# A change to a kernel

A Trainium2 kernel in raw Bass. Each change is traced through the code before it is run; then its result is given, and at the end why.

## The inputs

From the reference program:

~~~python
D_MODEL = 1024
BATCH = 1
SEQ = 512
DEPTH = 1
DEC_BATCH = 8
DEC_SEQ = 1
PAST_LEN = 4096
PAGE_SIZE = 128
D_A = D_MODEL
D_B = D_MODEL
D_C = D_MODEL
K_A = 3
K_B = 31
CHUNK = 128
C_GROUPS = 8
C_HEAD = D_C // C_GROUPS
N_BRANCH = 3
SPLIT_WIDTHS = (D_A, D_A, D_A, D_B, D_B, D_C, D_C, N_BRANCH * D_MODEL)
D_IN_TOTAL = 3 * D_A + 2 * D_B + 2 * D_C + N_BRANCH * D_MODEL
N_EXPERTS = 16
N_EXPERT_GROUPS = 4
EXPERTS_PER_GROUP = N_EXPERTS // N_EXPERT_GROUPS
TOP_K = 2
D_EXPERT = D_MODEL // 2
ALPHA = (2 * DEPTH) ** 0.25
BETA = (8 * DEPTH) ** -0.25
LN_EPS = 1e-5
kernel_name = 'parallel_conv_chunkmlp_moe_decode_step'
_drawn_inputs = setup_inputs
def setup_inputs(seed: int = 0) -> dict:
    key = jax.random.key(seed)
    ks = iter(jax.random.split(key, 40))
    f32 = jnp.float32
    def nrm(shape, scale):
        return jax.random.normal(next(ks), shape, f32) * scale
    return {
        'x_prompt': nrm((BATCH, SEQ, D_MODEL), 1.0),
        'x_sample': nrm((DEC_BATCH, DEC_SEQ, D_MODEL), 1.0),
        'state_conv_a': nrm((DEPTH, DEC_BATCH, K_A - 1, D_A), 1.0),
        'state_conv_b': nrm((DEPTH, DEC_BATCH, K_B - 1, D_B), 1.0),
        'w_in': nrm((DEPTH, D_MODEL, D_IN_TOTAL), D_MODEL ** -0.5),
        'conv_a_w': nrm((DEPTH, K_A, D_A), K_A ** -0.5),
        'w_a_out': nrm((DEPTH, D_A, D_MODEL), BETA * D_A ** -0.5),
        'conv_b_w': nrm((DEPTH, K_B, D_B), K_B ** -0.5),
        'conv_b_bias': nrm((DEPTH, D_B), 0.02),
        'norm_b_g': 1.0 + nrm((DEPTH, D_B), 0.1),
        'norm_b_b': nrm((DEPTH, D_B), 0.02),
        'w_b_out': nrm((DEPTH, D_B, D_MODEL), BETA * D_B ** -0.5),
        'v_norm_g': 1.0 + nrm((DEPTH, D_C), 0.1),
        'v_norm_b': nrm((DEPTH, D_C), 0.02),
        'w_spatial': nrm((DEPTH, C_GROUPS, CHUNK, CHUNK), CHUNK ** -0.5),
        'b_spatial': 1.0 + nrm((DEPTH, C_GROUPS, CHUNK), 0.1),
        'w_c_out': nrm((DEPTH, D_C, D_MODEL), BETA * D_C ** -0.5),
        'w_o': nrm((DEPTH, D_MODEL, D_MODEL), BETA * D_MODEL ** -0.5),
        'ln1_g': 1.0 + nrm((DEPTH, D_MODEL), 0.1),
        'ln1_b': nrm((DEPTH, D_MODEL), 0.02),
        'router_w': nrm((D_MODEL, N_EXPERTS), D_MODEL ** -0.5),
        'router_b': nrm((N_EXPERTS,), 0.01),
        'expert_w_gate': nrm((DEPTH, N_EXPERTS, D_MODEL, D_EXPERT), D_MODEL ** -0.5),
        'expert_w_up': nrm((DEPTH, N_EXPERTS, D_MODEL, D_EXPERT), D_MODEL ** -0.5),
        'expert_w_down': nrm((DEPTH, N_EXPERTS, D_EXPERT, D_MODEL), BETA * D_EXPERT ** -0.5),
        'ln2_g': 1.0 + nrm((DEPTH, D_MODEL), 0.1),
        'ln2_b': nrm((DEPTH, D_MODEL), 0.02),
    }
def setup_inputs(seed=0):
    import zlib
    import numpy as np
    out = dict(_drawn_inputs(seed))
    spreads = {}
    factors = {'norm_b_b': 8.0, 'v_norm_b': 2.778, 'ln2_b': 2.816, 'conv_b_bias': 3.829}
    for name, (base, spread) in spreads.items():
        noise = np.random.default_rng([zlib.crc32(name.encode()), seed]).standard_normal(out[name].shape)
        drawn = base * np.exp(spread * noise) if base else spread * noise
        out[name] = __import__('jax').numpy.asarray(drawn.astype(out[name].dtype))
    for name, factor in factors.items():
        out[name] = (out[name] * factor).astype(out[name].dtype)
    return out
~~~

## The kernel

This version passes the check below. Parts that the changes do not touch are left out, as marked.

~~~python
from contextlib import ExitStack
import concourse.bass as bass
from concourse import mybir
F32 = mybir.dt.float32
F32R = mybir.dt.float32r
BF16 = mybir.dt.bfloat16
I32 = mybir.dt.int32
ALU = mybir.AluOpType
ACT = mybir.ActivationFunctionType
AX = mybir.AxisListType
P = 128
D = 1024
KB = D // P
TP, TS = 512, 8
T = TP + TS
HALF = T // 2
NTB = 5
KA, KC = 3, 31
E, EF = 16, 512
FB = EF // P
GROUPS, PER_GROUP = 4, 4
C = 96
PASSES = -(-T // C)
ALPHA = 2.0 ** 0.25
# ... lines 25 to 27 left out
NROWS = R_STA + 2 * TS
# ... lines 29 to 32 left out
N_GB = N_GC + 2 * KB
N_WO = N_GB + 2 * KB
N_END = N_WO + KB
ROUNDS = [("rows", 1), ("xs", 0), ("sb0", 1), ("sb1", 0), ("ws0", 1), ("ws1", 0),
# ... lines 37 to 41 left out
DONE = {name: i + 1 for i, (name, _) in enumerate(ROUNDS)}
TILE = dict(ROUNDS)
BEFORE = {name: next((n for n, t in reversed(ROUNDS[:i]) if t == tile), None) for i, (name, tile) in enumerate(ROUNDS)}
class Tally:
    def __init__(self, eng, sem, start=0):
        self.eng, self.sem, self.base, self.n, self.var = eng, sem, start, 0, None
# ... lines 48 to 53 left out
    def wait(self, lag=0):
        self.eng.wait_ge(self.sem, self.value(lag))
    def enter(self, i, per):
        self.outer, self.per, self.var, self.n0 = self.n, per, i * per, self.n
# ... lines 58 to 65 left out
def build(nc, x_prompt, x_sample, state_conv_a, state_conv_b, w_in, conv_a_w, w_a_out, conv_b_w, conv_b_bias,
# ... lines 67 to 69 left out
    h_rows = nc.dram_tensor("h_rows", (T, D), F32, kind="Internal").ap()
    y_rows = nc.dram_tensor("y_rows", (PASSES * E * C, D), F32, kind="Internal").ap()
# ... lines 72 to 79 left out
    with ExitStack() as ctx:
# ... lines 81 to 90 left out
        def place(name, where, shape, dt=F32, plus=0):
            return nc.alloc_sbuf_tensor_at(name, shape, dt, offset=at[where] + plus)
# ... lines 93 to 98 left out
        def sem(name):
            return ctx.enter_context(nc.semaphore(name))
        p_hi, p_lo = place("p_hi", "P_HI", [P, KB, T], F32R), place("p_lo", "P_LO", [P, KB, T], F32R)
        q_hi, q_lo = place("q_hi", "Q_HI", [P, KB, T], F32R), place("q_lo", "Q_LO", [P, KB, T], F32R)
        x_hi, x_lo = place("x_hi", "X_HI", [P, KB, T], F32R), place("x_lo", "X_LO", [P, KB, T], F32R)
        cb = place("cb", "CB", [P, KB, T])
        v = place("v", "V", [P, KB, T])
        m = place("m", "M", [P, KB, T])
# ... lines 107 to 113 stand in the diff
        w_lo = place("w_lo", "RING", [P, 2, KB, P], F32R, plus=4 * D * 4)
        x_tok = place("x_tok", "V", [P, 4, D])
        rows = place("rows", "M", [NROWS, D])
        xs_tok = place("xs_tok", "M", [TS, D], plus=D * 4)
# ... lines 118 to 137 stand in the diff
        acc_b = sb("acc_b", [P, T])
        acc_a = sb("acc_a", [P, T])
# ... lines 140 to 143 left out
        ident = sb("ident", [P, P])
# ... lines 145 to 154 left out
        rw = sb("rw", [P, KB, E])
# ... lines 156 to 158 left out
        id_cols = sb("id_cols", [P, NTB, 2], BF16)
# ... lines 160 to 162 left out
        g_m1, g_m2, g_t, g_best = (sb(f"g{i}", [P, NTB, GROUPS]) for i in range(4))
        s_max, s_sum, s_w1, s_w2, s_ps, s_t, s_slot = (sb(f"s{i}", [P, NTB]) for i in range(7))
# ... lines 165 to 171 stand in the diff
        pr = [ctx.enter_context(nc.psum_tensor(f"pr{i}", [P, 2, 512], F32)) for i in range(2)]
        work = [ctx.enter_context(nc.psum_tensor(f"work{i}", [P, 2, 512], F32)) for i in range(2)]
        x_in, rows_in, states_in, spatial_in, late_in = (sem(n) for n in ("x_in", "rows_in", "states_in", "spatial_in", "late_in"))
# ... lines 175 to 177 left out
        w_rounded = sem("w_rounded")
        w_split = sem("w_split")
        proj_done = sem("proj_done")
        evacuated = sem("evacuated")
        gated = sem("gated")
        round_done = sem("round_done")
        dve_chain = sem("dve_chain")
        setup_done = sem("setup_done")
        summed = sem("summed")
        h_centred, h_white, sq_h_ready = sem("h_centred"), sem("h_white"), sem("sq_h_ready")
        centred = sem("centred")
        std_ready = sem("std_ready")
        std_used = sem("std_used")
        v_ready = sem("v_ready")
# ... lines 192 to 195 left out
        a_split, b_split, c_split, merged_split = sem("a_split"), sem("b_split"), sem("c_split"), sem("merged_split")
        conv_done = sem("conv_done")
# ... lines 198 to 204 stand in the diff
        logits_ready, exp_ready = sem("logits_ready"), sem("exp_ready")
        mb_ready = sem("mb_ready")
# ... lines 207 to 212 stand in the diff
        y_read = sem("y_read")
        var_ready, std2_ready, scale_ready, normed, fin_ready, fin_g = (sem(n) for n in ("var_ready", "std2_ready", "scale_ready", "normed", "fin_ready", "fin_g"))
        fin_out = [sem("fin_out0"), sem("fin_out1")]
# ... lines 216 to 229 stand in the diff
                "ws0": (setup_done, 4), "ws1": (setup_done, 5), "meanV": (centred, 1), "varV": (std_ready, 1),
                "meanB": (centred, 2), "varB": (std_ready, 2), "meanH": (h_centred, KB), "varH": (std_ready, 3),
# ... lines 232 to 242 left out
        def _(sp):
# ... lines 244 to 250 stand in the diff
                for r, role in enumerate((B_GATE, B_VAL, C_V, A_CG, A_H, A_BG)):
# ... lines 252 to 266 left out
            singles(N_WO, o_v, 0)
            def expert_load(ps, s, e, which):
# ... lines 269 to 321 stand in the diff
                sp.wait_ge(fin_ready, b + 1)
                dst = y_prompt[0, b * P:(b + 1) * P, :] if b < 4 else y_sample[:, 0, :]
                sp.dma_start(dst, fin[0:n, b % 2, :]).then_inc(fin_out[b % 2], 16)
# ... lines 325 to 327 left out
            sp.wait_ge(states_out, 32)
# ... lines 329 to 335 stand in the diff
                               pattern=[[-1, P]], channel_multiplier=1).then_inc(const_ready, 1)
            pool.memset(mean_w[:], 1.0 / D)
            pool.memset(eps_t[:], EPS).then_inc(const_ready, 1)
            pool.wait_ge(spatial_in, 48)
# ... lines 340 to 347 stand in the diff
            chain.inc(pool.memset(tri[:], 1.0))
            pool.memset(ones_b[:], 1.0)
            chain.wait()
# ... lines 351 to 355 left out
            pool.iota(c4[:].rearrange("p b (g i) -> p (b g) i", i=PER_GROUP), pattern=[[0, NTB * GROUPS], [-1, PER_GROUP]],
                      base=PER_GROUP, channel_multiplier=0, allow_small_or_imprecise_dtypes=True).then_inc(const_ready, 1)
# ... lines 358 to 364 stand in the diff
                for e in range(E):
                    t = e + n0
# ... lines 367 to 374 stand in the diff
                pool.wait_ge(y_read, 1)
                pool.wait_ge(slots_ready, 2)
                def fetch(b):
                    n = P if b < 4 else TS
                    for dst, slot in ((y_a, slot_a), (y_b, slot_b)):
                        pool.indirect_dma_start(out=dst[0:n, b % 2, :], out_offset=None, in_=table,
                                                in_offset=bass.IndirectOffsetOnAxis(ap=slot[0:n, b:b + 1], axis=0)).then_inc(y_in[b % 2], 16)
                fetch(0)
                fetch(1)
                for b in range(NTB):
                    n = P if b < 4 else TS
                    pool.wait_ge(normed, b + 1)
                    pool.tensor_tensor(fin[0:n, b % 2, :], fin[0:n, b % 2, :], ln2_rows[0:n, 0, :], ALU.mult).then_inc(fin_g, 1)
                    if b + 2 < NTB:
# ... lines 389 to 395 stand in the diff
            with pool.Else():
                finish(y_rows[0:E * C, :])
        @block.scalar
        def _(act):
            act.sem_inc(evacuated, 2)
# ... lines 401 to 406 left out
            act.dma_start(bs[:], b_spatial[0].partition_broadcast(P)).then_inc(spatial_in, 16)
            with nc.allow_non_contiguous_dma(reason="one weight per group"):
                act.dma_start(w00[:].unsqueeze(2), w_spatial[0, :, 0, 0:1].partition_broadcast(P)).then_inc(spatial_in, 16)
            act.dma_start(rw[:], router_w.rearrange("(k p) e -> p k e", p=P)).then_inc(late_in, 16)
            act.dma_start(rb[:], router_b.partition_broadcast(P)).then_inc(late_in, 16)
# ... lines 412 to 418 stand in the diff
            def halves(ap):
                return ap.rearrange("p (h t) -> p h t", h=2)
            for j in range(KB):
                act.wait_ge(x_turned, j + 1)
                act.activation(x_hi[:, j, 0:TP], pr[j // 2 % 2][:, j % 2, :], ACT.Copy).then_inc(x_rounded, 1)
            act.wait_ge(round_done, DONE["xs"])
            act.activation(x_hi[:, :, TP:T], work[TILE["xs"]][:, 0, 0:KB * TS].rearrange("p (k s) -> p k s", s=TS),
                           ACT.Copy).then_inc(x_rounded, 1)
# ... lines 427 to 429 left out
            with act.Fori(0, KB) as j:
                for r, (out, func, g) in enumerate(((halves(ev[0][:]), ACT.Sigmoid, 1), (halves(ev[1][:]), ACT.Copy, 1),
# ... lines 432 to 437 left out
                    else:
                        act.wait_ge(gated, j * 3 + g)
# ... lines 440 to 477 left out
            for c in range(4):
                act.wait_ge(round_done, DONE[f"vt{c}"])
                act.activation(vt[:, c, :].rearrange("p (h t) -> p h t", h=2), work[TILE[f"vt{c}"]][:], ACT.Copy).then_inc(vt_ready, 1)
            for i, (name, k) in enumerate((("tailB", 38), ("tailA", 10), ("tailV", 8))):
                act.wait_ge(round_done, DONE[name])
                act.activation(tails[0:k, i, :].rearrange("p (h t) -> p h t", h=2), work[TILE[name]][0:k], ACT.Copy).then_inc(tails_ready, 1)
# ... lines 484 to 493 left out
            for k in range(KB):
                act.wait_ge(h_centred, k + 1)
                act.activation(sq_h[:, k, :], m[:, k, :], ACT.Square).then_inc(sq_h_ready, 1)
            root("varH", 2)
            for k in range(KB):
# ... lines 499 to 541 stand in the diff
            for b in range(NTB):
                n = P if b < 4 else TS
# ... lines 544 to 552 left out
        def _(pe):
            pe.sem_inc(proj_done, 2)
# ... lines 555 to 565 left out
            mm.then_inc(round_done, 1)
            for k in range(KB):
                mm = pe.transpose(work[0][:, 0, k * TS:(k + 1) * TS], xs_tok[:, k * P:(k + 1) * P], ident[0:TS, 0:TS])
            mm.then_inc(round_done, 1)
            pe.wait_ge(states_in, 16)
            for i in range(2):
                work_wait(pe, f"sb{i}")
                for k in range(4 * i, 4 * i + 4):
                    for b in range(2):
                        q = (k - 4 * i)
                        mm = pe.transpose(work[TILE[f"sb{i}"]][:, q // 2, q % 2 * 240 + b * 120:q % 2 * 240 + b * 120 + 120],
                                          sb_tok[:, b, k * P:(k + 1) * P], ident[0:120, 0:120])
                mm.then_inc(round_done, 1)
            pe.wait_ge(spatial_masked, 1)
            for i in range(2):
                work_wait(pe, f"ws{i}")
                for g in range(4):
                    mm = pe.transpose(work[TILE[f"ws{i}"]][:, 0, g * P:(g + 1) * P], ws_nat[:, 4 * i + g, :], ident[:])
# ... lines 584 to 592 stand in the diff
                                           start=(k == 0 and w is w_hi and x is hi), stop=(k == KB - 1 and w is w_lo))
                mm.then_inc(proj_done, 1)
            def mean(name, z):
                work_wait(pe, name)
                for h in range(2):
                    mm = pe.matmul(work[TILE[name]][:, h, 0:HALF], mean_w[:], z[:, h * HALF:(h + 1) * HALF], start=True, stop=True)
                mm.then_inc(round_done, 1)
# ... lines 600 to 602 left out
            def pairs(n0, count, hi, lo, ready):
                with pe.Fori(0, count) as o:
                    project(0, o * 2 + n0, x_hi, x_lo)
                    pe.wait_ge(ready, KB)
# ... lines 607 to 636 left out
            for q in range(4):
# ... lines 638 to 643 left out
                mm.then_inc(round_done, 1)
# ... lines 645 to 647 left out
            pe.wait_ge(merged_split, KB)
            singles(N_WO, q_hi, q_lo)
            pe.wait_ge(summed, 5)
            mean("meanH", sums)
            work_wait(pe, "varH")
            for k in range(KB):
                pe.wait_ge(sq_h_ready, k + 1)
                for h in range(2):
                    mm = pe.matmul(work[TILE["varH"]][:, h, 0:HALF], mean_w[:], sq_h[:, k, h * HALF:(h + 1) * HALF],
# ... lines 657 to 669 stand in the diff
                work_wait(pe, f"ht{b}")
                for k in range(KB):
                    mm = pe.transpose(work[TILE[f"ht{b}"]][0:n, k // 4, k % 4 * P:(k % 4 + 1) * P], m[:, k, b * P:b * P + n], ident[:])
                mm.then_inc(round_done, 1)
# ... lines 674 to 676 left out
            for b in range(NTB):
                mm = pe.matmul(work[0][:, 0, b * E:(b + 1) * E], tri[:], mb[:, b, :], start=True, stop=(b == 0))
                for c in range(b):
                    mm = pe.matmul(work[0][:, 0, b * E:(b + 1) * E], ones_b[:], mb[:, c, :], start=False, stop=(c == b - 1))
# ... lines 681 to 737 stand in the diff
        @block.vector
        def _(dve):
            chain = Tally(dve, dve_chain)
            last = [chain]
            def do(ins, tally=chain):
                tally.inc(ins)
                last[0] = tally
            def settle():
                last[0].wait()
# ... lines 747 to 753 stand in the diff
            to_var, to_scale, to_fin = (Tally(dve, s) for s in (var_ready, scale_ready, fin_ready))
            def col(k, r):
                return par[:, bass.ds(k * NROWS + r, 1)]
            def blk(t, k, a=0, b=T):
                return t[:, bass.ds(k, 1), a:b].rearrange("p o t -> p (o t)")
# ... lines 759 to 767 left out
            dve.wait_ge(round_done, DONE["rows"])
            do(dve.tensor_copy(par[:], work[1][:, 0, 0:KB * NROWS]), to(setup_done))
            for i in range(2):
                dve.wait_ge(round_done, DONE[f"sb{i}"])
# ... lines 772 to 850 left out
            def merge(n0, o, b, how):
                dve.wait_ge(evacuated, o * 2 + (n0 + 1 + 3))
                gate, prod = ev[2 * b], ev[2 * b + 1]
# ... lines 854 to 857 left out
                settle()
                do(dve.tensor_tensor(blk(m, o), blk(m, o), gate[:], ALU.add), gates)
# ... lines 860 to 865 stand in the diff
                do(dve.tensor_tensor(lo, z, hi.bitcast(F32), ALU.subtract), tally)
            merge(N_GA, 0, 0, "first")
# ... lines 868 to 896 left out
            for i in range(KB):
# ... lines 898 to 901 left out
                gates.wait()
# ... lines 903 to 905 left out
            with dve.Fori(0, KB // 2) as i:
                for t, n in looped:
                    t.enter(i, n)
                for b in range(2):
# ... lines 910 to 913 left out
                    settle()
                    split(blk(cb, o), blk(p_hi, o), blk(p_lo, o), to(b_split))
# ... lines 916 to 922 stand in the diff
                for b in range(2):
                    merge(N_GB, i * 2 + b, b, "last")
                    settle()
                for t, _ in looped:
# ... lines 927 to 937 stand in the diff
                mk = m[:, k, :].rearrange("p (h t) -> p h t", h=2)
# ... lines 939 to 948 left out
            def step(ins, tally=chain):
                do(ins, tally)
                settle()
            step(dve.memset(probs[:], 0.0))
            dve.wait_ge(late_in, 32)
            dve.wait_ge(round_done, DONE["logits"])
# ... lines 955 to 988 left out
            dve.wait_ge(round_done, DONE["pos"])
# ... lines 990 to 994 left out
            def find_ids(ps, n0, hot, cast):
                for e in range(0, E, 2):
                    for s in range(2):
                        do(dve.tensor_tensor(onehot[:, s], rep(iota, 1, NTB), rep(posm[:, :, e + s], 2, C), ALU.is_equal), hot)
                    for s in range(2):
                        dve.wait_ge(ps.ids_mm, n0 + (e + s + 1))
# ... lines 1001 to 1014 stand in the diff
            find_ids(first, 0, hot, cast)
            last[0] = cast
            for oh, out in ((oh1, slot_a), (oh2, slot_b)):
# ... lines 1018 to 1022 left out
                step(dve.tensor_tensor(s_slot[:], s_slot[:], s_ps[:], ALU.add))
                for k in range(1, PASSES):
# ... lines 1025 to 1034 stand in the diff
                dve.sem_inc(further.ids_ready, 2)
                dve.wait_ge(first.y_ready, E + 1)
                hot, cast, us = Tally(dve, further.onehot_ready), Tally(dve, further.ids_ready, 2), Tally(dve, further.u_ready)
                more = Tally(dve, more_posm)
                with dve.Fori(0, PASSES - 1) as q:
# ... lines 1040 to 1046 left out
                    us.enter(q, 0)
                    experts(further, q * E, us)
# ... lines 1049 to 1060 stand in the diff
                settle()
                step(dve.bn_aggr(agg[0:n, s, 0:2], stats[0:n, s].rearrange("p h c -> p (h c)")), to_var)
# ... lines 1063 to 1095 left out
~~~

## The check

Each version is built for the chip and then run in the instruction-level simulator with its race detector on. The run must end, and the outputs must be finite and agree with the reference within bounds. A version can fail by a data race, a semaphore race, a deadlock, NaN or inf, wrong values, a read of memory that it has not written, or a refusal by the build. The simulator fills memory that was never written with NaN and refuses most reads of bytes that still belong to an earlier tile.

## Change 1, to the kernel above

~~~diff
--- before.py
+++ after.py
@@ -107,7 +107,7 @@
         sig_b = place("sig_b", "V", [P, KB, T])
         vt = place("vt", "Q_HI", [P, 4, D])
         sq = place("sq", "Q_LO", [P, KB, T])
-        sq_h = place("sq_h", "V", [P, KB, T])
+        sq_h = place("sq_h", "RING", [P, KB, T])
         tails = place("tails", "Q_LO", [38, 3, D])
         raw = place("raw", "RING", [P, 2, KB, P])
         w_hi = place("w_hi", "RING", [P, 2, KB, P], F32R, plus=2 * D * 4)
@@ -118,20 +118,20 @@
         sb_tok = place("sb_tok", "M", [120, 2, D], plus=2 * D * 4)
         ws_nat = place("ws_nat", "CB", [P, KB, P])
         sb_t = place("sb_t", "Q_LO", [P, KB, TS, KC - 1])
-        w_gate = [place("w_gate0", "P_HI", [P, KB, EF]), place("w_gate1", "Q_HI", [P, KB, EF])]
-        w_up = [place("w_up0", "P_HI", [P, KB, EF], plus=16384), place("w_up1", "Q_HI", [P, KB, EF], plus=16384)]
-        w_down = [place("w_down0", "P_HI", [P, FB, D], plus=32768), place("w_down1", "Q_HI", [P, FB, D], plus=32768)]
-        h_tok = place("h_tok", "X_LO", [P, NTB, D])
-        hs = place("hs", "X_LO", [C, 2, D], plus=NTB * D * 4)
-        hs_t = place("hs_t", "M", [P, 2, KB, C])
-        silu = place("silu", "M", [P, 2, FB, C], plus=2 * D * 4)
-        u_t = place("u_t", "M", [P, 2, FB, C], plus=3 * D * 4)
-        y_out = place("y_out", "RING", [C, 2, D])
-        ln2_rows = place("ln2_rows", "RING", [P, 2, D], plus=2 * D * 4)
-        onehot = place("onehot", "RING", [P, 2, NTB, C], BF16, plus=4 * D * 4)
-        y_a = place("y_a", "P_HI", [P, 2, D])
-        y_b = place("y_b", "P_HI", [P, 2, D], plus=2 * D * 4)
-        fin = place("fin", "P_HI", [P, 2, D], plus=4 * D * 4)
+        WB = KB * EF * 4
+        slot_at = ("P_HI", "Q_HI", "X_LO")
+        w_gate = [place(f"w_gate{i}", r, [P, KB, EF]) for i, r in enumerate(slot_at)]
+        w_up = [place(f"w_up{i}", r, [P, KB, EF], plus=WB) for i, r in enumerate(slot_at)]
+        w_down = [place(f"w_down{i}", r, [P, FB, D], plus=2 * WB) for i, r in enumerate(slot_at)]
+        h_tok = place("h_tok", "RING", [P, NTB, D])
+        hs = place("hs", "RING", [C, D])
+        y_out = place("y_out", "RING", [C, D], plus=D * 4)
+        onehot = place("onehot", "RING", [P, 2, NTB, C], BF16, plus=2 * D * 4)
+        y_a = place("y_a", "Q_HI", [P, 2, D])
+        y_b = place("y_b", "Q_HI", [P, 2, D], plus=2 * D * 4)
+        fin = place("fin", "Q_HI", [P, 2, D], plus=4 * D * 4)
+        h_back = place("h_back", "X_LO", [P, NTB, D])
+        ln2_rows = place("ln2_rows", "X_LO", [P, 2, D], plus=NTB * D * 4)
         ev = [sb(f"ev{i}", [P, T]) for i in range(5)]
         b_pad = sb("b_pad", [P, KC - 1 + T])
         a_pad = sb("a_pad", [P, KA - 1 + T])
@@ -165,7 +165,11 @@
         slot_a, slot_b = sb("slot_a", [P, NTB], I32), sb("slot_b", [P, NTB], I32)
         ids = sb("ids", [C, E], I32)
         count_i = sb("count_i", [P, 1], I32)
-        iota = ev[0][:, 0:C]
+        hs_t = place("hs_t", "ev0", [P, KB, C])
+        silu = place("silu", "ev2", [P, FB * C])
+        u_t = place("u_t", "ev3", [P, FB, C])
+        iota = ev[4][:, 0:C]
+        lg = ev[3]
         stats = sb("stats", [P, 2, 2, 6])
         agg = sb("agg", [P, 2, 4])
         assert cursor[0] <= nc.sbuf_usable_end - 64, (cursor[0], nc.sbuf_usable_end)
@@ -198,7 +202,6 @@
         b_normed, b_sig = sem("b_normed"), sem("b_sig")
         spatial_read = sem("spatial_read")
         pos_read = sem("pos_read")
-        h_pre = sem("h_pre")
         h_ready = sem("h_ready")
         h_tok_ready = sem("h_tok_ready")
         h_stored = sem("h_stored")
@@ -207,6 +210,8 @@
         count_ready = sem("count_ready")
         states_out = sem("states_out")
         slots_ready = sem("slots_ready")
+        back_in = sem("back_in")
+        lg_turned, lg_ready = sem("lg_turned"), sem("lg_ready")
         loads_begun, gathers_begun = sem("loads_begun"), sem("gathers_begun")
         more_posm = sem("more_posm")
         y_in = [sem("y_in0"), sem("y_in1")]
@@ -216,14 +221,14 @@
         class Pass:
             def __init__(self, tag):
                 self.onehot_ready, self.ids_mm, self.ids_ready = sem(tag + "onehot"), sem(tag + "ids_mm"), sem(tag + "ids_ready")
-                self.gathered = [sem(tag + "gathered0"), sem(tag + "gathered1")]
+                self.gathered = sem(tag + "gathered")
                 self.turned, self.hs_t_ready = sem(tag + "turned"), sem(tag + "hs_t")
-                self.gate_in = [sem(tag + "gate_in0"), sem(tag + "gate_in1")]
-                self.up_in = [sem(tag + "up_in0"), sem(tag + "up_in1")]
-                self.down_in = [sem(tag + "down_in0"), sem(tag + "down_in1")]
+                self.gate_in = [sem(tag + f"gate_in{i}") for i in range(3)]
+                self.up_in = [sem(tag + f"up_in{i}") for i in range(3)]
+                self.down_in = [sem(tag + f"down_in{i}") for i in range(3)]
                 self.gate_done, self.up_done, self.down_done = sem(tag + "gate_done"), sem(tag + "up_done"), sem(tag + "down_done")
                 self.silu_ready, self.u_ready, self.y_ready = sem(tag + "silu"), sem(tag + "u"), sem(tag + "y_ready")
-                self.stored = [sem(tag + "stored0"), sem(tag + "stored1")]
+                self.stored = sem(tag + "stored")
         first, further = Pass("first_"), Pass("more_")
         block = ctx.enter_context(nc.Block())
         READ = {"rows": (setup_done, 1), "xs": (x_split, KB + 1), "sb0": (setup_done, 2), "sb1": (setup_done, 3),
@@ -244,7 +249,7 @@
             sp.dma_start(x_tok[:], x_prompt[0].rearrange("(b p) n -> p b n", p=P)).then_inc(x_in, 16)
             sp.dma_start(xs_tok[:], x_sample[:, 0, :]).then_inc(x_in, 16)
             def load(slot, n, view, col):
-                sp.wait_ge(w_split, n + 1)
+                sp.wait_ge(w_split, n * 2 + 2)
                 sp.sem_inc(loads_begun, 1)
                 sp.dma_start(raw[:, slot], view[:, :, bass.ds(col, P)]).then_inc(raw_in[slot], 16)
             with sp.Fori(0, KB) as j:
@@ -269,53 +274,60 @@
                 dst, src, k, sems = {"gate": (w_gate, gate_v, KB, ps.gate_in), "up": (w_up, up_v, KB, ps.up_in),
                                      "down": (w_down, down_v, FB, ps.down_in)}[which]
                 sp.dma_start(dst[s][:], src[:, bass.ds(e * k, k), :]).then_inc(sems[s], 16)
-            def expert_pass(ps, row0, n0, ready):
-                for s in range(2):
-                    if s < len(ready):
-                        ready[s]()
-                    for which in ("gate", "up", "down"):
-                        expert_load(ps, s, s, which)
-                if ready:
-                    ready[2]()
-                def store(s, e, t):
-                    sp.wait_ge(ps.y_ready, t + 2)
-                    sp.dma_start(y_rows[bass.ds(e * C + row0, C), :], y_out[:, s]).then_inc(ps.stored[s], 16)
-                with sp.Fori(0, E // 2 - 1) as i:
-                    for s in range(2):
-                        e = i * 2 + s
-                        t = e + n0
-                        for which, done in (("gate", ps.gate_done), ("up", ps.up_done), ("down", ps.down_done)):
-                            sp.wait_ge(done, t + 1)
-                            expert_load(ps, s, e + 2, which)
-                        store(s, e, t)
-                for s in range(2):
-                    store(s, E - 2 + s, n0 + E - 2 + s)
-            def slot0_free():
-                sp.wait_ge(proj_done, 2 + N_WO + 1)
-            def slot1_free():
-                sp.wait_ge(h_pre, KB)
-                sp.wait_ge(proj_done, 2 + N_END)
+            MATRICES = ("gate", "up", "down")
+            def store(ps, e, t, row0):
+                sp.wait_ge(ps.y_ready, t + 2)
+                sp.dma_start(y_rows[bass.ds(e * C + row0, C), :], y_out[:]).then_inc(ps.stored, 16)
+            def reload(ps, s, e, t):
+                for which, done in zip(MATRICES, (ps.gate_done, ps.up_done, ps.down_done)):
+                    sp.wait_ge(done, t + 1)
+                    expert_load(ps, s, e + 3, which)
+            def expert_pass(ps, row0, n0):
+                with sp.Fori(0, 4) as i:
+                    for s in range(3):
+                        e = i * 3 + s
+                        reload(ps, s, e, e + n0)
+                        store(ps, e, e + n0, row0)
+                reload(ps, 0, 12, n0 + 12)
+                for e in range(12, E):
+                    store(ps, e, n0 + e, row0)
             def h_out():
                 for b in range(NTB):
                     n = P if b < 4 else TS
                     sp.wait_ge(h_tok_ready, b + 1)
                     sp.dma_start(h_rows[b * P:b * P + n, :], h_tok[0:n, b, :]).then_inc(h_stored, 16)
-            sp.sem_inc(first.stored[0], 16)
-            sp.sem_inc(first.stored[1], 16)
-            expert_pass(first, 0, 0, [slot0_free, slot1_free, h_out])
-            for s in range(2):
-                sp.wait_ge(first.stored[s], 16 * (E // 2 + 1))
+            sp.wait_ge(proj_done, 2 + N_WO)
+            for which in MATRICES:
+                expert_load(first, 0, 0, which)
+            sp.wait_ge(proj_done, 2 + N_END)
+            sp.wait_ge(gated, 28 + 3 * KB + KB - 1)
+            for which in MATRICES:
+                expert_load(first, 1, 1, which)
+            expert_load(first, 2, 2, "gate")
+            expert_load(first, 2, 2, "up")
+            sp.wait_ge(round_done, DONE["ht4"])
+            expert_load(first, 2, 2, "down")
+            h_out()
+            sp.sem_inc(first.stored, 16)
+            expert_pass(first, 0, 0)
+            sp.wait_ge(first.stored, 16 * (E + 1))
             n_max = further_passes(sp)
             with sp.If(n_max > C):
-                sp.sem_inc(further.stored[0], 16)
-                sp.sem_inc(further.stored[1], 16)
+                sp.sem_inc(further.stored, 16)
                 with sp.Fori(0, PASSES - 1) as q:
-                    expert_pass(further, q * (E * C) + E * C, q * E, [])
-                for s in range(2):
-                    sp.wait_ge(further.stored[s], 16 * (E // 2 * (PASSES - 1) + 1))
+                    for s in range(3):
+                        for which in MATRICES:
+                            expert_load(further, s, s, which)
+                    expert_pass(further, q * (E * C) + E * C, q * E)
+                sp.wait_ge(further.stored, 16 * (E * (PASSES - 1) + 1))
                 sp.nop()
             with sp.Else():
                 sp.nop()
+            sp.sem_inc(y_read, 1)
+            sp.dma_start(h_back[:, 0:4, :], h_rows[0:TP, :].rearrange("(b p) n -> p b n", p=P)).then_inc(back_in, 16)
+            sp.dma_start(h_back[0:TS, 4, :], h_rows[TP:T, :]).then_inc(back_in, 16)
+            sp.dma_start(ln2_rows[:, 0, :], ln2_g[0].partition_broadcast(P)).then_inc(back_in, 16)
+            sp.dma_start(ln2_rows[:, 1, :], ln2_b[0].partition_broadcast(P)).then_inc(back_in, 16)
             sp.sem_inc(y_read, 1)
             for b in range(NTB):
                 n = P if b < 4 else TS
@@ -329,7 +341,7 @@
         @block.gpsimd
         def _(pool):
             chain = Tally(pool, pool_chain)
-            pool.sem_inc(w_split, 2)
+            pool.sem_inc(w_split, 4)
             chain.inc(pool.memset(ident[:], 0.0))
             chain.wait()
             pool.affine_select(out=ident[:], in_=ident[:], compare_op=ALU.not_equal, fill=1.0, base=0,
@@ -340,8 +352,10 @@
             pool.affine_select(out=ws_nat[:], in_=ws_nat[:], compare_op=ALU.is_ge, fill=0.0, base=0,
                                pattern=[[0, KB], [-1, P]], channel_multiplier=1).then_inc(spatial_masked, 1)
             def lower(slot, n):
-                pool.wait_ge(w_rounded, n + 1)
-                pool.tensor_tensor(w_lo[:, slot], raw[:, slot], w_hi[:, slot].bitcast(F32), ALU.subtract).then_inc(w_split, 1)
+                for h in range(2):
+                    k = slice(h * KB // 2, (h + 1) * KB // 2)
+                    pool.wait_ge(w_rounded, n * 2 + (h + 1))
+                    pool.tensor_tensor(w_lo[:, slot, k], raw[:, slot, k], w_hi[:, slot, k].bitcast(F32), ALU.subtract).then_inc(w_split, 1)
             with pool.Fori(0, N_GA // 6) as j:
                 for r in range(6):
                     lower(r % 2, j * 6 + r)
@@ -358,7 +372,7 @@
             with pool.Fori(0, (N_END - N_GA) // 2) as j:
                 for s in range(2):
                     lower(s, j * 2 + (N_GA + s))
-            pool.wait_ge(h_pre, KB)
+            pool.wait_ge(gated, 28 + 4 * KB + KB - 1)
             pool.iota(iota, pattern=[[1, C]], base=0, channel_multiplier=0,
                       allow_small_or_imprecise_dtypes=True).then_inc(const_ready, 1)
             def gathers(ps, n0):
@@ -367,8 +381,8 @@
                     pool.wait_ge(ps.ids_ready, t + 3)
                     pool.wait_ge(ps.turned, t + 1)
                     pool.sem_inc(gathers_begun, 1)
-                    pool.indirect_dma_start(out=hs[:, e % 2, :], out_offset=None, in_=h_rows,
-                                            in_offset=bass.IndirectOffsetOnAxis(ap=ids[:, e:e + 1], axis=0)).then_inc(ps.gathered[e % 2], 16)
+                    pool.indirect_dma_start(out=hs[:], out_offset=None, in_=h_rows,
+                                            in_offset=bass.IndirectOffsetOnAxis(ap=ids[:, e:e + 1], axis=0)).then_inc(ps.gathered, 16)
             pool.wait_ge(h_stored, 16 * NTB)
             gathers(first, 0)
             def finish(table):
@@ -389,7 +403,7 @@
                         fetch(b + 2)
             n_max = further_passes(pool)
             with pool.If(n_max > C):
-                pool.wait_ge(first.turned, 2 + E)
+                pool.wait_ge(first.turned, 1 + E)
                 with pool.Fori(0, PASSES - 1) as q:
                     gathers(further, q * E)
                 finish(y_rows)
@@ -412,7 +426,9 @@
             def round_w(slot, use, n):
                 act.wait_ge(raw_in[slot], use * 16 + 16)
                 act.wait_ge(proj_done, n + 1)
-                act.activation(w_hi[:, slot], raw[:, slot], ACT.Copy).then_inc(w_rounded, 1)
+                for h in range(2):
+                    k = slice(h * KB // 2, (h + 1) * KB // 2)
+                    act.activation(w_hi[:, slot, k], raw[:, slot, k], ACT.Copy).then_inc(w_rounded, 1)
             def evacuate(n, src, out, func=ACT.Copy):
                 act.wait_ge(proj_done, n + 3)
                 act.activation(out, src[:, :, 0:HALF], func).then_inc(evacuated, 1)
@@ -499,43 +515,41 @@
                 act.wait_ge(h_white, k + 1)
                 act.activation(m[:, k, :], m[:, k, :], ACT.Identity, scale=par[:, k * NROWS + R_L1G:k * NROWS + R_L1G + 1],
                                bias=par[:, k * NROWS + R_L1B:k * NROWS + R_L1B + 1]).then_inc(h_ready, 1)
+            act.wait_ge(lg_turned, 1)
+            act.activation(lg[0:E, :].rearrange("p (h t) -> p h t", h=2), work[TILE["logits"]][0:E, :, 0:HALF], ACT.Copy).then_inc(lg_ready, 1)
             act.wait_ge(logits_ready, 1)
             act.activation(probs[:], probs[:], ACT.Exp).then_inc(exp_ready, 1)
             for b in range(NTB):
                 n = P if b < 4 else TS
                 act.wait_ge(round_done, DONE[f"ht{b}"])
                 act.activation(h_tok[0:n, b, :].rearrange("p (h t) -> p h t", h=2), work[TILE[f"ht{b}"]][0:n], ACT.Copy).then_inc(h_tok_ready, 1)
-            act.wait_ge(proj_done, 2 + N_END)
-            act.dma_start(ln2_rows[:, 0, :], ln2_g[0].partition_broadcast(P)).then_inc(late_in, 16)
-            act.dma_start(ln2_rows[:, 1, :], ln2_b[0].partition_broadcast(P)).then_inc(late_in, 16)
-            def turn_in(ps, s, t):
-                act.wait_ge(ps.turned, t + 3)
-                act.activation(hs_t[:, s].rearrange("p (h k) t -> p h (k t)", h=2), work[0][:, :, 0:KB // 2 * C], ACT.Copy).then_inc(ps.hs_t_ready, 1)
-            def expert(ps, s, t, i, ahead):
+            def turn_in(ps, t):
+                act.wait_ge(ps.turned, t + 2)
+                act.activation(hs_t[:].rearrange("p (h k) t -> p h (k t)", h=2), work[0][:, :, 0:KB // 2 * C], ACT.Copy).then_inc(ps.hs_t_ready, 1)
+            def expert(ps, t, ahead):
                 act.wait_ge(ps.gate_done, t + 1)
-                act.activation(silu[:, s], pr[s][:, 0, 0:FB * C].rearrange("p (f t) -> p f t", f=FB), ACT.Silu).then_inc(ps.silu_ready, 1)
+                act.activation(silu[:], pr[0][:, 0, 0:FB * C], ACT.Silu).then_inc(ps.silu_ready, 1)
                 if ahead:
-                    turn_in(ps, 1 - s, t + 1)
+                    turn_in(ps, t + 1)
                 act.wait_ge(ps.down_done, t + 1)
-                act.wait_ge(ps.stored[s], i * 16 + 16)
-                act.activation(y_out[:, s].rearrange("p (h n) -> p h n", h=2), work[1][0:C], ACT.Copy).then_inc(ps.y_ready, 1)
-            def expert_pass(ps, n0, i0):
-                turn_in(ps, 0, n0)
-                with act.Fori(0, E // 2 - 1) as i:
-                    for s in range(2):
-                        expert(ps, s, i * 2 + s + n0, i + i0, True)
-                for s in range(2):
-                    expert(ps, s, n0 + (E - 2 + s), i0 + (E // 2 - 1), s == 0)
+                act.wait_ge(ps.stored, t * 16 + 16)
+                act.activation(y_out[:].rearrange("p (h n) -> p h n", h=2), work[1][0:C], ACT.Copy).then_inc(ps.y_ready, 1)
+            def expert_pass(ps, n0):
+                turn_in(ps, n0)
+                with act.Fori(0, 5) as i:
+                    for s in range(3):
+                        expert(ps, i * 3 + s + n0, True)
+                expert(ps, n0 + E - 1, False)
             act.sem_inc(first.hs_t_ready, 1)
             act.sem_inc(first.y_ready, 1)
             act.wait_ge(mb_ready, 1)
-            expert_pass(first, 0, 0)
+            expert_pass(first, 0)
             n_max = further_passes(act)
             with act.If(n_max > C):
                 act.sem_inc(further.hs_t_ready, 1)
                 act.sem_inc(further.y_ready, 1)
                 with act.Fori(0, PASSES - 1) as q:
-                    expert_pass(further, q * E, q * (E // 2))
+                    expert_pass(further, q * E)
                 act.nop()
             with act.Else():
                 act.nop()
@@ -584,9 +598,10 @@
                 mm.then_inc(round_done, 1)
             pe.wait_ge(x_split, KB + 1)
             def project(slot, n, hi, lo):
-                pe.wait_ge(w_split, n + 3)
                 pe.wait_ge(evacuated, n + 1)
                 for k in range(KB):
+                    if k % (KB // 2) == 0:
+                        pe.wait_ge(w_split, n * 2 + (5 + k // (KB // 2)))
                     for w, x in ((w_hi, hi), (w_hi, lo), (w_lo, hi)):
                         for h in range(2):
                             mm = pe.matmul(pr[slot][:, h, 0:HALF], w[:, slot, k, :], x[:, k, h * HALF:(h + 1) * HALF],
@@ -657,13 +672,17 @@
                                    start=(k == 0), stop=(k == KB - 1))
             mm.then_inc(round_done, 1)
             pe.wait_ge(late_in, 32)
-            pe.wait_ge(h_ready, KB)
             work_wait(pe, "logits")
+            for k in range(KB):
+                pe.wait_ge(h_ready, k + 1)
+                for h in range(2):
+                    mm = pe.matmul(work[TILE["logits"]][0:E, h, 0:HALF], rw[:, k, :], m[:, k, h * HALF:(h + 1) * HALF],
+                                   start=(k == 0), stop=(k == KB - 1))
+            mm.then_inc(lg_turned, 1)
+            pe.wait_ge(lg_ready, 1)
             for b in range(NTB):
                 n = P if b < 4 else TS
-                for k in range(KB):
-                    mm = pe.matmul(work[0][0:n, 0, b * E:(b + 1) * E], m[:, k, b * P:b * P + n], rw[:, k, :],
-                                   start=(k == 0), stop=(k == KB - 1))
+                mm = pe.transpose(work[TILE["logits"]][0:n, 0, b * E:(b + 1) * E], lg[0:E, b * P:b * P + n], ident[0:E, 0:E])
             mm.then_inc(round_done, 1)
             for b in range(NTB):
                 n = P if b < 4 else TS
@@ -681,57 +700,60 @@
             for b in range(NTB):
                 mm = pe.matmul(work[0][:, 0, NTB * E:(NTB + 1) * E], ones_b[:], mb[:, b, :], start=(b == 0), stop=(b == NTB - 1))
             mm.then_inc(round_done, 1)
-            def find_ids(ps, n0):
-                with pe.Fori(0, E // 2) as i:
-                    pe.wait_ge(ps.y_ready, n0 + 1)
-                    for s in range(2):
-                        pe.wait_ge(ps.onehot_ready, i * 2 + s + n0 + 1)
-                        pe.wait_ge(ps.ids_ready, i * 2 + s + n0 + 1)
-                        for b in range(NTB):
-                            mm = pe.matmul(work[1][0:C, s, 0:2], onehot[:, s, b, :], id_cols[:, b, :], start=(b == 0), stop=(b == NTB - 1))
-                        mm.then_inc(ps.ids_mm, 1)
-            def turn(ps, s, t, use):
-                pe.wait_ge(ps.gathered[s], use * 16 + 16)
-                pe.wait_ge(ps.hs_t_ready, t + 1)
+            def find_ids(ps, n0, e):
+                for s in range(2):
+                    pe.wait_ge(ps.onehot_ready, n0 + (e + s + 1))
+                    pe.wait_ge(ps.ids_ready, n0 + (e + s + 1))
+                    for b in range(NTB):
+                        mm = pe.matmul(work[1][0:C, s, 0:2], onehot[:, s, b, :], id_cols[:, b, :], start=(b == 0), stop=(b == NTB - 1))
+                    mm.then_inc(ps.ids_mm, 1)
+            def turn(ps, t):
+                pe.wait_ge(ps.gathered, t * 16 + 16)
                 for k in range(KB):
-                    mm = pe.transpose(work[0][:, k // 4, k % 4 * C:(k % 4 + 1) * C], hs[:, s, k * P:(k + 1) * P], ident[0:C, 0:C])
+                    mm = pe.transpose(work[0][:, k // 4, k % 4 * C:(k % 4 + 1) * C], hs[:, k * P:(k + 1) * P], ident[0:C, 0:C])
                 mm.then_inc(ps.turned, 1)
-            def expert(ps, s, t, use, ahead):
+            def expert(ps, s, t, use, ahead, ids=False):
                 pe.wait_ge(ps.hs_t_ready, t + 2)
                 for h, (w, landed, done) in enumerate(((w_gate, ps.gate_in, ps.gate_done), (w_up, ps.up_in, ps.up_done))):
                     pe.wait_ge(landed[s], use * 16 + 16)
                     for f in range(FB):
                         for k in range(KB):
-                            mm = pe.matmul(pr[s][:, h, f * C:(f + 1) * C], w[s][:, k, f * P:(f + 1) * P], hs_t[:, s, k, :],
+                            mm = pe.matmul(pr[0][:, h, f * C:(f + 1) * C], w[s][:, k, f * P:(f + 1) * P], hs_t[:, k, :],
                                            start=(k == 0), stop=(k == KB - 1))
                     mm.then_inc(done, 1)
+                if ids:
+                    for e in range(2, E, 2):
+                        find_ids(ps, t, e)
                 if ahead:
-                    turn(ps, 1 - s, t + 1, use + s)
+                    turn(ps, t + 1)
                 pe.wait_ge(ps.down_in[s], use * 16 + 16)
                 pe.wait_ge(ps.u_ready, t + 1)
                 pe.wait_ge(ps.y_ready, t + 1)
                 for f in range(FB):
                     for h in range(2):
-                        mm = pe.matmul(work[1][0:C, h, :], u_t[:, s, f, :], w_down[s][:, f, h * 512:(h + 1) * 512],
+                        mm = pe.matmul(work[1][0:C, h, :], u_t[:, f, :], w_down[s][:, f, h * 512:(h + 1) * 512],
                                        start=(f == 0), stop=(f == FB - 1))
                 mm.then_inc(ps.down_done, 1)
-            def expert_pass(ps, n0, i0):
-                find_ids(ps, n0)
-                turn(ps, 0, n0, i0)
-                with pe.Fori(0, E // 2 - 1) as i:
-                    for s in range(2):
-                        expert(ps, s, i * 2 + s + n0, i + i0, True)
-                for s in range(2):
-                    expert(ps, s, n0 + (E - 2 + s), i0 + (E // 2 - 1), s == 0)
-            pe.sem_inc(first.turned, 2)
+            def expert_pass(ps, n0, uses):
+                find_ids(ps, n0, 0)
+                turn(ps, n0)
+                for s in range(3):
+                    expert(ps, s, n0 + s, uses[s], True, ids=(s == 0))
+                with pe.Fori(1, 5) as i:
+                    for s in range(3):
+                        expert(ps, s, i * 3 + s + n0, i + uses[s], True)
+                expert(ps, 0, n0 + E - 1, uses[0] + 5, False)
+            pe.sem_inc(first.turned, 1)
             pe.wait_ge(h_tok_ready, NTB)
-            expert_pass(first, 0, 0)
+            expert_pass(first, 0, (0, 0, 0))
             n_max = further_passes(pe)
             with pe.If(n_max > C):
-                pe.sem_inc(further.turned, 2)
+                pe.sem_inc(further.turned, 1)
                 pe.wait_ge(first.y_ready, E + 1)
                 with pe.Fori(0, PASSES - 1) as q:
-                    expert_pass(further, q * E, q * (E // 2))
+                    expert_pass(further, q * E, (q * 6, q * 5, q * 5))
+                    pe.wait_ge(further.y_ready, q * E + (E + 1))
+                    pe.nop()
                 pe.nop()
             with pe.Else():
                 pe.nop()
@@ -747,7 +769,7 @@
             gates = Tally(dve, gated, 3)
             dve.sem_inc(gated, 3)
             tallies = {s: Tally(dve, s) for s in (setup_done, x_split, tail_cols, a_split, b_split, c_split, merged_split, conv_done,
-                                                  b_normed, centred, summed, h_centred, h_white, std_used, v_ready, spatial_read, h_pre)}
+                                                  b_normed, centred, summed, h_centred, h_white, std_used, v_ready, spatial_read)}
             def to(s):
                 return tallies[s]
             to_logits, to_mb, to_count, to_slots = (Tally(dve, s) for s in (logits_ready, mb_ready, count_ready, slots_ready))
@@ -860,6 +882,10 @@
                 if how == "last":
                     settle()
                     split(blk(m, o), blk(q_hi, o), blk(q_lo, o), to(merged_split))
+                    settle()
+                    do(dve.tensor_scalar(blk(m, o), blk(x_hi, o).bitcast(F32), ALPHA, None, ALU.mult))
+                    settle()
+                    do(dve.scalar_tensor_tensor(blk(m, o), blk(x_lo, o).bitcast(F32), ALPHA, blk(m, o), ALU.mult, ALU.add))
             def split(z, hi, lo, tally):
                 do(dve.tensor_copy(hi, z))
                 settle()
@@ -916,7 +942,7 @@
                     settle()
                 for t, _ in looped:
                     t.leave(KB // 2)
-            looped = ((chain, 4), (gates, 2), (to(merged_split), 2))
+            looped = ((chain, 8), (gates, 2), (to(merged_split), 2))
             with dve.Fori(0, KB // 2) as i:
                 for t, n in looped:
                     t.enter(i, n)
@@ -927,11 +953,9 @@
                     t.leave(KB // 2)
             for i in range(KB):
                 dve.wait_ge(evacuated, N_WO + i + 3)
-                do(dve.scalar_tensor_tensor(m[:, i, :], x_hi[:, i, :].bitcast(F32), ALPHA, ev[2 * (i % 2)][:], ALU.mult, ALU.add), gates)
-                settle()
-                do(dve.scalar_tensor_tensor(m[:, i, :], x_lo[:, i, :].bitcast(F32), ALPHA, m[:, i, :], ALU.mult, ALU.add), to(h_pre))
+                do(dve.tensor_tensor(m[:, i, :], m[:, i, :], ev[2 * (i % 2)][:], ALU.add), gates)
                 if i:
-                    to(h_pre).wait()
+                    settle()
                     do(dve.tensor_tensor(sums[:], m[:, 0, :] if i == 1 else sums[:], m[:, i, :], ALU.add), chain if i < KB - 1 else to(summed))
             dve.wait_ge(round_done, DONE["meanH"])
             for k in range(KB):
@@ -1001,14 +1025,10 @@
                         with nc.allow_low_precision(reason="whole numbers"):
                             do(dve.tensor_reduce(ids[:, e + s:e + s + 1], work[1][0:C, s, 0:2], AX.X, ALU.add), cast)
             def experts(ps, n0, tally):
-                def one(s, t):
-                    dve.wait_ge(ps.silu_ready, t + 1)
-                    dve.wait_ge(ps.up_done, t + 1)
-                    do(dve.tensor_tensor(u_t[:, s].rearrange("p f t -> p (f t)"), silu[:, s].rearrange("p f t -> p (f t)"),
-                                         pr[s][:, 1, 0:FB * C], ALU.mult), tally)
-                with dve.Fori(0, E // 2) as i:
-                    for s in range(2):
-                        one(s, i * 2 + s + n0)
+                with dve.Fori(0, E) as e:
+                    dve.wait_ge(ps.silu_ready, e + n0 + 1)
+                    dve.wait_ge(ps.up_done, e + n0 + 1)
+                    do(dve.tensor_tensor(u_t[:].rearrange("p f t -> p (f t)"), silu[:], pr[0][:, 1, 0:FB * C], ALU.mult), tally)
             hot, cast, us = Tally(dve, first.onehot_ready), Tally(dve, first.ids_ready, 2), Tally(dve, first.u_ready)
             dve.sem_inc(first.ids_ready, 2)
             dve.wait_ge(const_ready, 4)
@@ -1025,10 +1045,6 @@
                     step(dve.tensor_scalar(s_t[:], s_ps[:], float(k * C), float(E * C - C), ALU.is_ge, ALU.mult))
                     step(dve.tensor_tensor(s_slot[:], s_slot[:], s_t[:], ALU.add))
                 step(dve.tensor_copy(out[:], s_slot[:]), to_slots)
-            dve.wait_ge(h_stored, 16 * NTB)
-            for b in range(NTB):
-                n = P if b < 4 else TS
-                do(dve.tensor_scalar(h_tok[0:n, b, :], h_tok[0:n, b, :], ALPHA, None, ALU.mult))
             experts(first, 0, us)
             n_max = further_passes(dve)
             with dve.If(n_max > C):
@@ -1049,12 +1065,15 @@
                 dve.nop()
             with dve.Else():
                 dve.nop()
-            dve.wait_ge(late_in, 64)
+            dve.wait_ge(back_in, 64)
+            for b in range(NTB):
+                n = P if b < 4 else TS
+                do(dve.tensor_scalar(h_back[0:n, b, :], h_back[0:n, b, :], ALPHA, None, ALU.mult))
             def combine(b):
                 n, s = P if b < 4 else TS, b % 2
                 dve.wait_ge(y_in[s], 32 * (b // 2) + 32)
                 a = y_a[0:n, s, :]
-                step(dve.scalar_tensor_tensor(a, a, s_w1[0:n, b:b + 1], h_tok[0:n, b, :], ALU.mult, ALU.add))
+                step(dve.scalar_tensor_tensor(a, a, s_w1[0:n, b:b + 1], h_back[0:n, b, :], ALU.mult, ALU.add))
                 step(dve.scalar_tensor_tensor(a, y_b[0:n, s, :], s_w2[0:n, b:b + 1], a, ALU.mult, ALU.add))
                 for h in range(2):
                     do(dve.bn_stats(stats[0:n, s, h, :], y_a[0:n, s, h * 512:(h + 1) * 512]))
~~~

### Trace

1. Hunks in order.
- sq_h moves V→RING. Weights get three slots at P_HI, Q_HI and X_LO. h_tok, hs, y_out and onehot are all placed in RING. y_a, y_b and fin go to Q_HI; h_back and ln2_rows to X_LO.
- hs_t, silu and u_t go over ev0, ev2 and ev3; iota is ev[4] and lg is ev[3].
- h_pre is dropped; back_in, lg_turned and lg_ready are added. Pass semaphores: one `gathered`, one `stored`, three per weight matrix.
- SP: w_split threshold, weight loads, stores, h_back reload, a second y_read increment.
- Pool: halves in `lower`, iota wait on gated, single hs buffer.
- ACT: half roundings, lg copy, single-buffered experts.
- PE: half waits, logits as [E,T] then transposed, find_ids split up, expert on pr[0] only.
- DVE: m preloaded with ALPHA·x in merge, h_pre removed, `experts` single-buffered, h_tok scaling and its h_stored wait removed, h_back scaled instead.

2. Split counts. `pool.sem_inc(w_split, 4)`, then two per tile. Load n needs tile n-2 lowered: 4+2(n-1)=2n+2, as written. For n=0 that is 2, already met. PE first half of tile n needs 4+2n+1=2n+5, second half 2n+6; both match. `w_rounded` n*2+h+1 matches one increment per half. ACT overwrites w_hi only after `proj_done >= n+1`, meaning tile n-2 done over a base of 2. Counts close.

3. RING in bytes per partition. raw covers 0..8192, w_hi 8192..16384, w_lo 16384..24576. sq_h is 8·520·4=16640 bytes. Its writer waits on `h_centred`, which follows meanH and hence all projections in PE order, and `summed`. All raw readers finished before those projections. Closed.
h_tok is 5·4096=20480 bytes, 0..20480. Its writes wait on ht rounds, which PE issues after varH read sq_h; PE matmuls complete in order. Closed.

4. Other tenants of RING: hs is 0..4096, y_out 4096..8192, onehot 8192 to 8192+2·5·96·2=10112. h_tok block b starts at 4096·b, so onehot lies inside block 2 (8192..12288). Each tenant therefore needs h_tok stored to h_rows first.
- hs: Pool runs `pool.wait_ge(h_stored, 16 * NTB)` before `gathers`. Ordered.
- y_out: ACT writes after down_done, which needs gathered, which needs h_stored. Ordered.
- onehot: DVE writes it in `find_ids(first, 0, hot, cast)`. What holds that write back?

5. Trace DVE up to the first onehot write. It waits `round_done` for "logits", then "pos", then `dve.sem_inc(first.ids_ready, 2)`, `dve.wait_ge(const_ready, 4)`, then find_ids. The e=0 iteration writes onehot[:, 0] and onehot[:, 1] before its first `ids_mm` wait.
- Does "pos" imply the store? PE issues the pos matmuls after the ht transposes and after mb; it waits `h_tok_ready, NTB` only after pos. Even h_tok_ready would say only that ACT copied, not that the DMA read finished.
- Does const_ready 4 imply it? That increment is the iota's, and Pool issues it after a gated wait and before its own h_stored wait. No.
- The only printed DVE wait on h_stored was `dve.wait_ge(h_stored, 16 * NTB)`, which stood after find_ids and the slots, and is deleted. In the old layout onehot sat at RING+16384 while h_tok sat in X_LO, so the two were apart.
- DVE lines 955 to 988 and 990 to 994 are left out. They are unchanged, and no printed line gives them a link to h_stored.

6. The other side: SP `h_out` waits `h_tok_ready >= b + 1` and issues `sp.dma_start(h_rows[...], h_tok[0:n, b, :]).then_inc(h_stored, 16)`. For b=2 it reads bytes 8192..12288 on 128 partitions. SP waits on nothing from DVE after find_ids, and DVE waits on nothing from that DMA. The Trainium skill's DMA page says that only the full completion increment shows a DMA to be over, most of its fixed 2 µs being completion. So the read of h_tok block 2 and the bf16 onehot write have no order. If the write comes first, rows 256..383 of h_rows hold overwritten words.

7. Weight slots. Slots of 49152 bytes span almost three 16640-byte regions; the `at` table is left out. Slot 1 waits on gated 28+3·KB+KB-1=59 and on proj_done 2+N_END. The x_hi/x_lo reads in merge come after the gates increment, so 59 alone would not cover the last of them. The DVE final adds follow `merge(...)`, `settle()` in DVE order, and the later WO projections need evacuated, which needs ev buffers released by those final adds. That seems to order N_END after the reads, though part of the ACT code is left out. The slot 2 down matrix waits for ht4, the last PE read of m.

8. ev aliases. hs_t is 3072 bytes over ev0 and ev1 (4160 if adjacent), silu 1536 in ev2, u_t 1536 in ev3, iota 384 in ev4. lg is read by the transposes before the logits round, and DVE writes u_t long after. Iota waits for gated 67, the final add by the same counting as 59. No fault visible.

9. Logits: per half, 260 fp32 columns on 16 partitions in one bank each, with start at k=0. ACT copies after lg_turned, PE waits lg_ready before transposing into the same bank. Ordered.

10. Expert loop. `turned` base 1: gather t waits t+1, so the previous turn is done before hs is overwritten. ACT hs_t copy waits turned t+2; PE turn t+1 comes after gate and up of t have read hs_t, so a single hs_t is safe. In the next expert, pr[0] up output is overwritten once hs_t_ready of t+1 is met; down of t, waiting on u_ready t+1, stands ahead of it in PE order, so DVE has read the old values. The gate half has been read by the silu that u depended on. Slot uses: 16 experts over three slots give 6, 5, 5, matching `(q * 6, q * 5, q * 5)`. SP reloads e+3 for e=0..12, up to 15. In the expert loop work[1] is guarded by the y_ready, ids_ready and u_ready waits.

11. Tail. h_back, ln2_rows and y_a overwrite weight slots only after all stores. y_read rises twice, and Pool waits for 1; both increments come from SP after the last store, so the early one is sufficient. `back_in` 64 matches four DMAs of 16.

12. Weighing: counts and the remaining aliases hold as far as printed. The onehot placement inside h_tok block 2, with no DVE wait on h_stored, is a structural unordered pair on every run of the first pass, met before any expert output. A race detector should report it before damaged values reach an output. The forecast is a data race between the DVE onehot write and the DMA read of h_tok.

Verdict before the run: it fails with a data race (chance of passing: 6 in 100).

### Result

The version read memory that it had not written, or went out of bounds.

~~~text
RuntimeError: Attempt to read data for sbuf tensor h_tok_81 (id: 38) accessed memory that's potentially conflicting with
  - onehot_84 (line 92, 
~~~

## Trying a fix

Steps 5 and 6 found it: the refused read is of `h_tok_81` (id 38), conflicting with `onehot_84`, placed through line 92; the message ends there. DVE needs `h_stored` before its first `onehot` write. Likewise, `combine(0)` reads `h_back` with no wait after DVE's scaling; `settle()` supplies it.

~~~diff
--- before.py
+++ after.py
@@ -1033,4 +1033,5 @@
             dve.sem_inc(first.ids_ready, 2)
             dve.wait_ge(const_ready, 4)
+            dve.wait_ge(h_stored, 16 * NTB)
             find_ids(first, 0, hot, cast)
             last[0] = cast
@@ -1070,4 +1071,5 @@
                 n = P if b < 4 else TS
                 do(dve.tensor_scalar(h_back[0:n, b, :], h_back[0:n, b, :], ALPHA, None, ALU.mult))
+            settle()
             def combine(b):
                 n, s = P if b < 4 else TS, b % 2
~~~

The five stores give `h_stored` 80, so every read of `h_tok` ends before `onehot` is written. SP reaches them through ACT and the ht rounds, none of which needs a onehot, so no cycle appears. `settle()` counts increments already issued on `chain` and adds none. No bytes move. The remaining risk is the weight slots over regions whose offsets and some readers are left out, which this early stop may have hidden. Chance of passing: 82 in 100.

The patched version passed the check.

The pass confirms that no `onehot` write now precedes the reads of `h_tok`; on a chip it was not run. The wait cures the fault and keeps the layout, but gives up the overlap of the first one-hot writes with the stores. Placing `onehot` behind `h_tok`, at `plus=NTB * D * 4`, bytes 20480 to 22400 of RING, would keep that overlap. No run tested `settle()` alone, so its need is not proven.

## Why change 1 failed

The deciding rule is in the check's own text: most reads of bytes that now stand under another tensor's name are refused, whichever values they hold. Before the change `h_tok` stood in X_LO and `onehot` in RING, so the late `dve.wait_ge(h_stored, 16 * NTB)` did not have to guard the one-hot writes.

A chip is exposed too. The DMA page of the Trainium skill says that only the full completion count shows a transfer to be over. A `onehot` write that lands first puts its bf16 values into `h_rows` for tokens 256 to 383 (not run).

The second rule is that a DVE read of what DVE has just written needs a wait or an explicit drain, since issue order alone does not make it safe. The old scaling of `h_tok` had the expert loop between it and its reader; that of `h_back` is followed by the definition of `combine`, whose calls stand in left-out lines. If `combine(0)` comes first, only the other four scalings and the `y_in` wait lie between the one of block 0 and its read, and that wait does not cover the scaling.

The trace in hindsight. Steps 4 to 6 reached the cause; step 12 failed in naming the report. It wrote "A race detector should report it" and never weighed the other check over the same pair, the one that "refuses most reads of bytes that still belong to an earlier tile". Step 6 had even stated the case that meets it, "If the write comes first", but followed it only to damaged rows.

Step 11 checked only the counts and that the new tenants come after the stores. It did not test the scaling of `h_back`, done with `do(...)` on `chain`, against its read in `combine`, where no printed wait on `chain` stands between; `y_in` does not cover it. The patched version adds a `settle()` there. The message does not concern that read, and its effect was not run by itself.

To carry over. When a change lays two named SBUF tensors over the same bytes, require an order, by one wait, a chain of waits or an explicit drain, from the last use of the first to the first write of the second. If it is missing and the write can come first, forecast the refused read as well as the race.
